# A change to a kernel

A Trainium2 kernel in Tile. Each change is traced through the code before it is run; then its result is given, and at the end why.

## The inputs

From the reference program:

~~~python
D_MODEL = 1024
BATCH = 1
SEQ = 1024
DEPTH = 1
N_META = 16
CHUNK = 64
META_PAD = (-N_META) % CHUNK
GLA_H = 4
GLA_DK = D_MODEL // 2 // GLA_H
GLA_DV = D_MODEL // GLA_H
GLA_LR = 16
GLA_TAU = 16.0
ML_H = 4
ML_DK = D_MODEL // 2 // ML_H
ML_DV = D_MODEL // ML_H
ML_CONV = 4
ML_F_BIAS = 3.0
D_FF = ((8 * D_MODEL // 3) + 127) // 128 * 128
FFN_CONV = 3
EPS = 1e-6
GLA_QK = GLA_H * GLA_DK
GLA_V = GLA_H * GLA_DV
ML_QK = ML_H * ML_DK
ML_V = ML_H * ML_DV
IN_SIZES = (GLA_QK, GLA_QK, GLA_V, GLA_V, GLA_LR,
            ML_QK, ML_QK, ML_V, ML_V, ML_H, ML_H,
            D_MODEL, D_MODEL)
N_IN = sum(IN_SIZES)
kernel_name = 'hybrid_gla_mlstm_convffn_meta'
_drawn_inputs = setup_inputs
def setup_inputs(seed: int = 0) -> dict:
    key = jax.random.key(seed)
    ks = jax.random.split(key, 24)
    nrm = lambda k, shape, s: jax.random.normal(k, shape, jnp.float32) * s
    f_off = sum(IN_SIZES[:10])
    b_in = nrm(ks[4], (DEPTH, N_IN), 0.02)
    b_in = b_in.at[:, f_off:f_off + ML_H].add(ML_F_BIAS)
    return {
        'x': jax.random.normal(ks[0], (BATCH, SEQ, D_MODEL), jnp.float32),
        'meta': nrm(ks[1], (N_META, D_MODEL), 1.0),
        'norm_mix': 1.0 + nrm(ks[2], (DEPTH, D_MODEL), 0.02),
        'w_in': nrm(ks[3], (DEPTH, D_MODEL, N_IN), D_MODEL ** -0.5),
        'b_in': b_in,
        'gla_w_gate': nrm(ks[5], (DEPTH, GLA_LR, GLA_QK), GLA_LR ** -0.5),
        'gla_b_gate': nrm(ks[6], (DEPTH, GLA_QK), 0.02),
        'gla_norm': 1.0 + nrm(ks[7], (DEPTH, GLA_DV), 0.02),
        'ml_conv_w': nrm(ks[8], (DEPTH, ML_CONV, 2 * ML_QK), ML_CONV ** -0.5),
        'ml_conv_b': nrm(ks[9], (DEPTH, 2 * ML_QK), 0.02),
        'ml_norm': 1.0 + nrm(ks[10], (DEPTH, ML_V), 0.02),
        'w_branch_gla': nrm(ks[11], (DEPTH, GLA_V, D_MODEL), GLA_V ** -0.5),
        'w_branch_ml': nrm(ks[12], (DEPTH, ML_V, D_MODEL), ML_V ** -0.5),
        'w_out': nrm(ks[13], (DEPTH, D_MODEL, D_MODEL), D_MODEL ** -0.5),
        'norm_ffn': 1.0 + nrm(ks[14], (DEPTH, D_MODEL), 0.02),
        'ffn_w_up': nrm(ks[15], (DEPTH, D_MODEL, 2 * D_FF), D_MODEL ** -0.5),
        'ffn_conv_w': nrm(ks[16], (DEPTH, FFN_CONV, 2 * D_FF), FFN_CONV ** -0.5),
        'ffn_conv_b': nrm(ks[17], (DEPTH, 2 * D_FF), 0.02),
        'ffn_w_down': nrm(ks[18], (DEPTH, D_FF, D_MODEL), D_FF ** -0.5),
        'norm_final': 1.0 + nrm(ks[19], (D_MODEL,), 0.02),
    }
def setup_inputs(seed=0):
    import zlib
    import numpy as np
    out = dict(_drawn_inputs(seed))
    spreads = {}
    factors = {'norm_mix': 3.16,
     'gla_b_gate': 8.0,
     'gla_norm': 8.0,
     'ml_conv_b': 64.0,
     'ml_norm': 64.0,
     'norm_ffn': 11.501,
     'ffn_conv_b': 11.531,
     'norm_final': 8.065}
    for name, (base, spread) in spreads.items():
        noise = np.random.default_rng([zlib.crc32(name.encode()), seed]).standard_normal(out[name].shape)
        drawn = base * np.exp(spread * noise) if base else spread * noise
        out[name] = __import__('jax').numpy.asarray(drawn.astype(out[name].dtype))
    for name, factor in factors.items():
        out[name] = (out[name] * factor).astype(out[name].dtype)
    return out
~~~

## The kernel

This version passes the check below. Parts that the changes do not touch are left out, as marked.

~~~python
from contextlib import ExitStack, nullcontext
from itertools import chain, islice
import concourse.bass as bass
import concourse.tile as tile
from concourse import mybir
from concourse._compat import with_exitstack
from concourse.masks import make_identity
F32 = mybir.dt.float32
F32R = mybir.dt.float32r
U8 = mybir.dt.uint8
AF = mybir.ActivationFunctionType
OP = mybir.AluOpType
PSUM = bass.MemoryType.PSUM
DRAM = bass.MemoryType.DRAM
P = 128
# ... lines 16 to 18 left out
T = NM + SEQ
# ... lines 20 to 22 left out
NC = SEQ // P
H = 4
DV = 256
FF = 2816
NJ = FF // P
# ... lines 28 to 38 left out
def hybrid_kernel(ctx, tc, x, meta, norm_mix, w_in, b_in, gla_w_gate, gla_b_gate, gla_norm,
# ... lines 40 to 44 left out
    w_bg, w_bm, w_o, w_up, w_dn = w_branch_gla[0], w_branch_ml[0], w_out[0], ffn_w_up[0], ffn_w_down[0]
# ... lines 46 to 48 left out
    def hp(n):
        return tc.high_priority(offset=max(1, min(n, tc.cur_priority - floor[0])))
# ... lines 51 to 53 left out
    wp = wctx.enter_context(tc.tile_pool(name="wp", bufs=3))
# ... lines 55 to 77 left out
    def prep(src, shape, name):
        raw = wp.tile(shape, F32, name="wr_" + name, tag="wr", bufs=2)
        for c, ap in src if isinstance(src, list) else [(slice(None), src)]:
            nc.sync.dma_start(raw[:, :, c], ap)
        wH = wp.tile(shape, F32R, name="wH_" + name, tag="wH")
        wL = wp.tile(shape, F32R, name="wL_" + name, tag="wL")
        nc.scalar.activation(wH, raw, AF.Copy)
        nc.vector.tensor_tensor(wL, raw, wH.bitcast(F32), OP.subtract)
# ... lines 86 to 88 left out
    def wsrc(w, k0, nk, n0, n):
        return w[k0 * P:(k0 + nk) * P, n0:n0 + n].rearrange("(k p) n -> p k n", p=P)
    class Units:
        def __init__(self):
            self.specs, self.got, self.done, self.limit, self.close, self.after = [], {}, 0, 1 << 30, (), None
        def add(self, *spec):
            self.specs.append(spec)
            return len(self.specs) - 1
        def get(self, u, ahead=2):
            while self.done <= min(u + ahead, len(self.specs) - 1, max(u, self.limit)):
                shut = self.done in self.close
                with hp(1 if self.done < 3 or shut else PRI_W), tc.issue_after(self.after) if shut else nullcontext():
# ... lines 101 to 105 left out
    PRI_W, PRI_E, PRI_Q, PRI_D, PRI_N, PRI_RAW = 2500, 2500, 600, 600, 400, 100
    U = Units()
    U.limit = 5
    def proj_cm(u, thirds, base, evac, kouter=False):
        wH, wL = U.get(u, 2 if u > 2 else 0)
        if kouter:
            pts = [ps.tile([P, 512], F32, name=f"pj{u}_{t0}", tag="pj", bufs=3) for t0, n in thirds]
            for k in range(NK):
# ... lines 114 to 117 left out
                if k == NK - 1:
                    with hp(PRI_E):
# ... lines 120 to 123 left out
        for t0, n in thirds:
# ... lines 125 to 133 left out
            with hp(PRI_E):
                evac(pt[:, :n], t0, n)
            yield 12 * n * COL
    def together(*gens):
        gens = list(gens)
        while gens:
            for g in list(gens):
                try:
                    w = next(g)
# ... lines 143 to 146 left out
    def proj_v(us, bB, slot, lo, done=lambda c, pt: None, groups=tuple((c,) for c in range(NC + 1))):
        for u in us:
            U.get(u)
        w0 = U.got[us[0]][0]
        ks, n = w0.shape[1], w0.shape[2]
        at = [(us[k // ks], k % ks) for k in range(NK)]
        pts = {}
        def bank(c):
            pts[c] = ps.tile([P, 512], F32, name=f"pv{us[0]}_{c}", tag="pj", bufs=3)
# ... lines 156 to 163 left out
        def evac(c):
            pt = pts.pop(c)
            with hp(PRI_E):
# ... lines 167 to 183 left out
    def u_cm(w, n0, name):
        return U.add(wsrc(w, 0, NK, n0, P), [P, NK, P], name)
    def u_v(n0, name):
        return [U.add(wsrc(w_in, 4 * g, 4, n0, DV), [P, 4, DV], f"{name}{g}") for g in range(2)]
# ... lines 188 to 204 left out
    def v_units(s):
# ... lines 206 to 209 left out
        for k0, nk in ((0, 3), (3, 3), (6, 2)):
            parts = [(slice(0, DV), wsrc(w_in, k0, nk, O_GV, DV))]
            parts += [(slice(DV + p0, DV + p0 + n), wsrc(w_in, k0, nk, off, n)) for p0, off, n in SMALL]
            uv[0].append(U.add(parts, [P, nk, DV + NS], f"gv0_{k0}"))
# ... lines 214 to 234 left out
    def rows(dst, ap, off, n):
        small.append((dst, bass.AP(tensor=ap.tensor, offset=ap.offset + off, ap=[[P, n], [1, P]])))
# ... lines 237 to 239 left out
    at, nrow = [], 0
    for ap, off, n in segs:
        rows(va[nrow:nrow + n, :], ap, off, n)
        at.append(nrow)
# ... lines 244 to 247 left out
    for p0, off, n in SMALL:
        small.append((bsm[p0:p0 + n], bass.AP(tensor=b_in.tensor, offset=b_in.offset + off, ap=[[1, n], [1, 1]])))
# ... lines 250 to 273 left out
    def norm_x(i):
# ... lines 275 to 278 left out
        junk = xs.tile([P, D], F32, name=f"xj{i}", tag="of", bufs=1)
        nc.scalar.activation(junk[:n, :D], xt[:n, :D], AF.Square, accum_out=ss[:n])
        with hp(40):
# ... lines 282 to 287 left out
        for g in range(2):
# ... lines 289 to 293 left out
            for j in range(4):
                k = 4 * g + j
                turned.append(nc.tensor.transpose(tp[:, j, :n], xt[:n, k * P:(k + 1) * P], ident[:n, :n]))
# ... lines 297 to 304 left out
    def idle(n, w=256):
        with tc.issue_after(turned[-1].ins) if turned else nullcontext():
# ... lines 307 to 312 left out
    for g in range(2):
        turned.append(nc.tensor.matmul(gmix[:, 512 * g:512 * (g + 1)], ones, grow[:, 512 * g:512 * (g + 1)], start=True, stop=True))
# ... lines 315 to 341 left out
    def masks(pool):
# ... lines 343 to 351 left out
        for b in (16, 8, 4, 2, 1):
# ... lines 353 to 355 left out
            for odd in range(2):
                half = mf[:, 64 * odd:64 * odd + 64].rearrange("p (n w) -> p n w", w=b)
                for base, sg in (((P - 1) * odd, -1), (b - 1 - (P - 1) * odd, 1)):
                    nc.gpsimd.affine_select(out=half, in_=half, compare_op=OP.is_ge, fill=0.0, base=base,
# ... lines 360 to 403 left out
    def v_early():
# ... lines 405 to 425 left out
        def done(c, pt):
            z = zs[c] = gp.tile([P, NS], F32, name=f"z{c}", tag="z", bufs=6)
            with hp(PRI_E):
# ... lines 429 to 450 left out
    def gate_rows():
        t = gp.tile([P, 2, NA], F32R, name="wg0", tag="oB").rearrange("p a b -> p (a b)")[:NM, :1024]
        raw, lo = t[:, :512].bitcast(F32), t[:, 512:]
        nc.sync.dma_start(raw, gla_w_gate[0])
        nc.scalar.activation(wg[:NM], raw, AF.Copy)
        nc.scalar.activation(wg[2 * NM:], raw, AF.Copy)
        nc.vector.tensor_tensor(lo, raw, wg[:NM].bitcast(F32), OP.subtract)
        nc.sync.dma_start(wg[NM:2 * NM].bitcast(F32), lo.bitcast(F32))
        n, w = 26, T // 26
        at = lrs[4:8].rearrange("h (a b) -> h a b", b=w)
# ... lines 461 to 475 left out
    def load_r(s):
        heads[s]["r"] = []
        for j in range(2):
            r = hd.tile([P, T], F32, name=f"r{s}_{j}", tag="r", bufs=2)[:, :NP]
            nc.sync.dma_start(r, rdr[2 * s + j])
            heads[s]["r"].append(r)
# ... lines 482 to 546 left out
    def post(s, o, om, sc, ncols):
# ... lines 548 to 552 left out
        if s < 3:
            ahead[s + 1].append(level(s + 1, 2))
# ... lines 555 to 575 left out
            oH = hd.tile([P, T], F32R, name=f"oH{s}_{j}", tag=("of", "oH")[j], bufs=1)[:, :NP]
# ... lines 577 to 585 left out
    def decay(s):
        la = wtile(f"la{s}")
        pre = []
        for t0, n in TH_ALL:
            pt = ps.tile([P, 512], F32, name=f"pre{s}_{t0}", tag="s", bufs=3)
            decays["pre"] = nc.tensor.matmul(pt[:, :n], wg[:, P * s:P * (s + 1)], raw_s[:3 * NM, t0:t0 + n], start=True, stop=True)
            pre.append((pt[:, :n], slice(t0, t0 + n)))
# ... lines 593 to 596 left out
        if s == 0:
            with tc.issue_after(last.ins):
                last = nc.scalar.add_instruction(mybir.InstLoadActFuncSet(act_func_set_id=EXP_LN, name=nc.get_next_instruction_name()))
        with tc.issue_after(last.ins):
# ... lines 601 to 605 left out
    def level(s, b, between=None):
# ... lines 607 to 636 left out
        with tc.issue_after(between().ins) if between else nullcontext():
# ... lines 638 to 641 left out
    def gla(s):
# ... lines 643 to 647 left out
        Ac = [An[:, c // 2, :] if c % 2 else A[:, c, :] for c in range(NC)]
        def scores_diagonal():
            for g in range(2):
# ... lines 651 to 654 left out
                mark = nc.vector.copy_predicated(An if g else A.rearrange("p (i c) t -> p i c t", c=2)[:, :, 0, :],
                                                 lmask[0][:, None, :].to_broadcast([P, 4, P]), pt)
            return mark
        def turn():
            pt = ps.tile([P, 4, P], F32, name=f"sct{s}", tag="s", bufs=3)
            nc.tensor.matmul(pt, flip, A.rearrange("p (i c) t -> p i c t", c=2)[:, :, 1, :], start=True, stop=True)
# ... lines 661 to 666 left out
        def scores_large(pk, b):
            m = 64 // b
            pt = products(pk, b)
            for c in range(2):
                A2 = An if c else A.rearrange("p (i c) t -> p i c t", c=2)[:, :, 0, :]
# ... lines 672 to 675 left out
        def scores_small(pk, b):
            pt = products(pk, b)
            dst = A.rearrange("p (i c) (n h w) -> p i (c n) h w", c=2, h=2, w=b)[:, :, :, 1, :]
# ... lines 679 to 685 left out
        for b in LEVELS[len(pks):]:
            pks.append(level(s, b, (lambda: scores_small(pks.pop(0), b // 4)) if b > 2 else None))
# ... lines 688 to 694 left out
        def rows_step(mark):
            with tc.issue_after(mark.ins), tc.issue_after(diagonal.ins):
                next(rows, None)
# ... lines 698 to 702 left out
        be = hd.tile([P, NC + 1], F32, name=f"be{s}", tag="be", bufs=2)
# ... lines 704 to 709 left out
        with tc.issue_after(small[0].ins):
# ... lines 711 to 724 left out
        with tc.issue_after(diagonal.ins):
            nc.vector.tensor_tensor(qh[:, :SEQ], qh[:, :SEQ], qv, OP.mult)
        KT = hd.tile([P, T], F32, name=f"KT{s}", tag="of", bufs=1)
# ... lines 728 to 771 left out
        for c2 in range(NC // 2):
# ... lines 773 to 775 left out
            for i in range(2):
                c = 2 * c2 + i
                st.append(S)
                if c < NC - 1:
                    Sn = state(f"S{s}_{c}")
                    with hp(PRI_E):
# ... lines 782 to 804 left out
        for w in post(s, o, om[:, :DV], sc, [cc(C_GN + j) for j in range(2)]):
            yield w
            next(rows, None)
        for _ in rows:
            yield 0.5
    def mlstm(s):
# ... lines 811 to 814 left out
        MB = hd.tile([P, T], F32, name=f"MB{s}", tag="raw", bufs=1)
# ... lines 816 to 824 left out
        kc = conv(hh["k"], 4 + h, "A", f"kc{s}")
# ... lines 826 to 828 left out
        with tc.issue_after(decays["rows"].ins):
# ... lines 830 to 841 left out
        KT = hd.tile([P, T], F32, name=f"KT{s}", tag="of", bufs=1)
# ... lines 843 to 930 left out
    for p in range(2):
        n = (W0, W1)[p]
        for kk in range(2):
# ... lines 934 to 937 left out
            ra, rc, t12 = temp("ra", "oA", 2), temp("rc", "oB"), temp("t12", "SB")
            t34 = temp("t34", "A22")
# ... lines 940 to 942 left out
            nc.vector.tensor_tensor(t12[:, 0], rc[:, 0], ra[:, 0], OP.subtract)
            nc.vector.tensor_tensor(t34[:, 0], rc[:, 1], rc[:, 0], OP.subtract)
            nc.vector.tensor_tensor(t12[:, 1], rc[:, 1], t12[:, 0], OP.subtract)
            nc.vector.tensor_tensor(t34[:, 1], ra[:, 1], t12[:, 1], OP.subtract)
            for r0, t in ((0, t12), (8, t34)):
# ... lines 948 to 958 left out
    psG = psG_ctx.enter_context(tc.tile_pool(name="psG", bufs=1, space=PSUM, reuse_waits="tile"))
# ... lines 960 to 965 left out
    def block_weights(q):
        off = GP[q][0]
        rg = wp.tile([P, NK, P], F32, name=f"gg{q}", tag="wr", bufs=2)
        nc.sync.dma_start(rg, wsrc(w_in, 0, NK, off, P))
        ru = wp.tile([P, NK, P], F32, name=f"gu{q}", tag="wr", bufs=2)
        nc.sync.dma_start(ru, wsrc(w_in, 0, NK, off + P, P))
# ... lines 972 to 991 left out
        nc.sync.dma_start(g_raw, wsrc(w_in, 4, 4, off + P, P))
# ... lines 993 to 1011 left out
    def gate_piece(q, p):
        n, at = (W0, W1)[p], W0 * p
        V, X, Y, Z = (psG.tile([P, 512], F32, name=f"g{b}{q}_{p}", tag=f"{b}{p}") for b in "VXYZ")
# ... lines 1015 to 1018 left out
        u2 = g_u2[:, p, :n]
# ... lines 1020 to 1023 left out
        gate_product(X, q, p, "A11", "B11", True, True)
        with hp(PRI_E):
            nc.scalar.activation(g1, V[:, :n], AF.Copy)
            first.append(nc.vector.tensor_tensor(g1, X[:, :n], g1, OP.add))
# ... lines 1028 to 1031 left out
        gate_product(X, q, p, "S2", "T2", False, True)
        with hp(PRI_E):
            nc.scalar.activation(u2, X[:, :n], AF.Copy)
            nc.vector.tensor_tensor(e2, Y[:, h2], u2[:, h2], OP.add)
# ... lines 1036 to 1039 left out
        with hp(PRI_E):
            nc.vector.tensor_tensor(e1, Y[:, h2], u2[:, h2], OP.add)
            nc.vector.tensor_tensor(g2, Z[:, :n], u2, OP.add)
# ... lines 1043 to 1056 left out
    def weights_step(q):
        if q < len(GP):
            with hp(PRI_W if q == 0 else 1), tc.issue_after(first[0].ins) if q == 1 else nullcontext():
                next(gw[q])
# ... lines 1061 to 1063 left out
    V_PRODUCTS = {1: {"X": ("B11", "A11"), "V": ("B21", "A12"), "Y": ("T1", "S1"), "Z": ("T3", "S3")},
                  2: {"X": ("T2", "S2"), "Y": ("B22", "S4"), "Z": ("T4", "A22")}}
    V_OPS, V_BIAS, V_OUT, V_U2, V_RAW = {}, {}, {}, {}, {}
    def v_fetch(i):
# ... lines 1068 to 1073 left out
        raw = wp.tile([P, 2, 2 * DV], F32, name=f"vr{i}", tag="wr", bufs=2)
        nc.sync.dma_start(raw, w_in[:, off:off + 2 * DV].rearrange("(h k p) n -> p h k n", h=2, p=P)[:, :, k])
        a11, a12, a21, a22 = raw[:, 0, :DV], raw[:, 1, :DV], raw[:, 0, DV:], raw[:, 1, DV:]
        t = gp.tile([P, 2, DV], F32, name=f"vs{i}", tag="SA")
        h, l = (wp.tile([P, 4, DV], F32R, name=f"v{x}{i}", tag="w" + x) for x in "HL")
        def split(j, src):
            n = src.shape[1]
            nc.scalar.activation(h[:, j:j + n], src, AF.Copy)
            nc.vector.tensor_tensor(l[:, j:j + n], src, h[:, j:j + n].bitcast(F32), OP.subtract)
        nc.vector.tensor_tensor(t[:, 0], a21, a22, OP.add)
        if ph == 1:
            nc.vector.tensor_tensor(t[:, 1], a11, a21, OP.subtract)
            split(0, raw[:, :, :DV])
            names = ("A11", "A12", "S1", "S3")
            split(2, t)
            V_OPS[i] = {x: (h[:, j], l[:, j]) for j, x in enumerate(names)}
        else:
            nc.vector.tensor_tensor(t[:, 0], t[:, 0], a11, OP.subtract)
            nc.vector.tensor_tensor(t[:, 1], a12, t[:, 0], OP.subtract)
            split(0, t)
            split(2, raw[:, :, DV:])
            V_OPS[i] = {x: (h[:, j], l[:, j]) for j, x in enumerate(("S2", "S4", "A21", "A22"))}
            V_RAW[i] = raw[:, :, :DV]
    def v_product(i, t, b):
# ... lines 1098 to 1108 left out
        for j, (a, w) in enumerate(((xh, wh), (xh, wl), (xl, wh))):
            opens = ph == 1 and k == 0 and j == 0
            with tc.issue_after(V_OPEN[b, t % 2].ins) if opens and t > 1 else nullcontext():
# ... lines 1112 to 1115 left out
    def v_meta(i):
# ... lines 1117 to 1120 left out
        with hp(1):
            nc.scalar.activation(m[:, 0:2], V_RAW[i], AF.Copy)
            nc.vector.tensor_tensor(m[:, 2:4], V_RAW[i], m[:, 0:2].bitcast(F32), OP.subtract)
        for h in range(2):
            c0 = 48 * (4 * h + k)
            for a, ws in enumerate(((m[:, h], m[:, 2 + h]), V_OPS[i][("A21", "A22")[h]])):
                for j, w in enumerate(ws):
                    opens = k == 0 and h == 0 and j == 0
                    with tc.issue_after(V_OPEN["m"].ins) if opens and a else nullcontext():
# ... lines 1130 to 1136 left out
    def v_first(s, t):
        tag, bufs = (("oA", 2), ("oA", 2), ("oB", 1), ("A22", 1))[t]
        o = V_OUT[s, t] = gp.tile([P, 2, 2, DV], F32, name=f"vo{s}_{t}", tag=tag, bufs=bufs)
        bias = V_BIAS[s][:, :DV]
        with hp(PRI_E):
            nc.vector.tensor_tensor(o[:, 0, 0], v_bank("X", t), bias, OP.add)
# ... lines 1143 to 1145 left out
    def v_second(s, t):
        o = V_OUT[s, t]
        with hp(PRI_E):
            u = V_U2[s]
            nc.vector.tensor_tensor(u, v_bank("X", t).unsqueeze(1).to_broadcast([P, 2, DV]),
# ... lines 1151 to 1156 left out
    def v_meta_out(s):
        pt = V_BANKS["m"]
        lo = gp.tile([NM, 2 * DV], F32, name=f"vlo{s}", tag="SA")
        with hp(PRI_E):
# ... lines 1161 to 1168 left out
    for q in range(len(GP)):
        for p in range(2):
            g = gate_piece(q, p)
            next(g)
            if p == 1:
                weights_step(q + 1)
            next(g)
            if p == 1:
                weights_step(q + 1)
            if behind:
                next(behind)
# ... lines 1180 to 1183 left out
            if q == 0 and p == 1:
                with tc.issue_after(last.ins):
                    masks(gp)
            next(g)
            behind = g
    next(behind)
    gate_store(len(GP) - 1)
    i = 0
    while i < len(V_STEPS):
# ... lines 1193 to 1197 left out
        with hp(1):
# ... lines 1199 to 1212 left out
        with hp(1):
# ... lines 1214 to 1224 left out
    hd = heads_ctx.enter_context(tc.tile_pool(name="hd", bufs=1, side="right", reuse_waits="tile"))
    ps = heads_ctx.enter_context(tc.tile_pool(name="ps", bufs=1, space=PSUM, reuse_waits="tile"))
    for tag, w, n in (("oH", T, 1), ("of", T, 1), ("k1", T + 3, 1), ("junk", DV, 1), ("om", DV + 1, 1), ("raw", T, 1),
                      ("r", T, 2), ("S", DV + 1, 4), ("w", T, 5)):
        for i in range(n):
            t = hd.tile([P, w], F32R if tag == "raw" else F32, name=f"{tag}_{i}", tag=tag, bufs=n)
            if tag == "raw":
                raw_s, raw_f = t, t.bitcast(F32)
                with hp(PRI_RAW):
# ... lines 1234 to 1243 left out
    A = hd.tile([P, NC, P], F32, name="A", tag="A", bufs=1)
    nc.gpsimd.memset(A, 0.0)
    tcol = hd.tile([P, NC + 1, 4, 4], F32, name="tcol")
    side, credit, gap = [], 0.0, 5.0
    def advance():
        nonlocal gap
        while side:
            s, n, gen = side[0]
            try:
                next(gen)
# ... lines 1254 to 1277 left out
    def branch_gla(j):
# ... lines 1279 to 1285 left out
        for k, i in order:
# ... lines 1287 to 1290 left out
            if k == NK - 1:
                with hp(PRI_E):
# ... lines 1293 to 1298 left out
    for s in range(8):
        if s == 0:
            decay(0)
        side.append([s, 0, (gla if s < 4 else mlstm)(s)])
        if s == 0:
            kq1 = kq_proj(1)
            with tc.issue_after(decays["pre"].ins):
                w1 = next(kq1)
# ... lines 1307 to 1339 left out
    r2 = r2_ctx.enter_context(tc.tile_pool(name="r2", bufs=1, side="right", reuse_waits="tile"))
# ... lines 1341 to 1344 left out
    uo = [[[U.add(wsrc(w_o, 4 // w * g, 4 // w, DV * c, DV * w), [P, 4 // w, DV * w], f"wo{i}{m}{g}") for g in range(2 * w)]
           for m, (c, w) in enumerate(SPAN[i])] for i in range(2)]
    def prod3(u, X, kouter, name, between=None):
# ... lines 1348 to 1352 left out
        XH, XL = X
# ... lines 1354 to 1369 left out
    for p in "HL":
# ... lines 1371 to 1373 left out
        for i in range(3):
            U.after = nc.sync.dma_start(t[i][:, :, :NP].bitcast(F32), osc["m", p][2 * i:2 * i + 2].rearrange("k p n -> p k n")).ins
    for k in (6, 7):
        for p in "HL":
            U.after = nc.sync.dma_start(om_[p][k].bitcast(F32), osc["m", p][k]).ins
    U.close = ubm[2:3]
    om_ = om_["H"], om_["L"]
    for j in range(n_bg):
        U.after = nc.sync.dma_start(yg[j], ysc[j]).ins
    second_gates = {}
    def load_gate(j):
# ... lines 1385 to 1389 left out
        with hp(100):
            U.after = nc.sync.dma_start(t, gsc["b"][j]).ins
# ... lines 1392 to 1395 left out
    for j in range(n_bg, NK):
        pt = prod3(ubg[j], og, False, "bg")
        with hp(PRI_E):
            nc.vector.tensor_tensor(th(yg[j]), pt, th(yg[j]), OP.mult)
    r1_ctx.close()
    ry = mix_ctx.enter_context(tc.tile_pool(name="ry", bufs=1, reuse_waits="tile"))
# ... lines 1402 to 1419 left out
    def down_sums(k, raw, t, hl=None):
        nc.sync.dma_start(raw, w_dn2[:, :, k, :])
        nc.vector.tensor_tensor(t[:, 0:2], raw[:, :, 512:], raw[:, 0].rearrange("p (a n) -> p a n", n=512), OP.subtract)
        nc.vector.tensor_tensor(t[:, 2], raw[:, 1, 512:], t[:, 0], OP.subtract)
        nc.vector.tensor_tensor(t[:, 3], raw[:, 1, :512], t[:, 2], OP.subtract)
        nc.sync.dma_start(wts[k], t)
        if hl:
            for i, src in enumerate((raw[:, :, :512], t[:, 0:2])):
# ... lines 1428 to 1435 left out
    for j in range(NK):
        sb = second_gates.pop(j)
        def merge(i, pt):
            with hp(PRI_E):
# ... lines 1440 to 1446 left out
        with hp(PRI_E):
# ... lines 1448 to 1450 left out
            for _ in range((0, 2, 1, 1, 0, 0, 0, 0)[j]):
                k = next(sums)
                raw, t = (ry.tile([P, 2048], F32, name=f"ws{p}{k}", tag=f"R{p}{(3, 1)[k % 2]}") for p in "HL")
                hl = [ry.tile([P, 4, 512], F32R, name=f"wsp{p}", tag=f"R{p}1") for p in "HL"] if k < KS else None
                with hp(1), tc.issue_after(U.after):
                    down_sums(k, raw.rearrange("p (h n) -> p h n", h=2), t.rearrange("p (q n) -> p q n", q=4), hl)
        with hp(PRI_E if j == NK - 1 else 1):
# ... lines 1458 to 1464 left out
    psF = ctx.enter_context(tc.tile_pool(name="psF", bufs=1, space=PSUM, reuse_waits="tile"))
    hacc = []
    for t in range(NC + 1):
# ... lines 1468 to 1472 left out
        hacc.append(a)
    gffn = wp.tile([P, T], F32, name="gffn", tag="gst", bufs=1)[:, :D]
    nc.sync.dma_start(gffn, rowb(norm_ffn, 0, D))
    hsc = dram.tile([NC, P, D], F32, name="hsc")
    hss = const.tile([P, NC + 1, 4], F32, name="hss", tag="hss")
    nc.vector.memset(hss, 0.0)
    W0, W1 = 258, 256
    spare = {}
    Br, Bt = {}, {}
    def pieces(i):
        for p in "HL":
            if i:
                r = [ry.tile([P, 8, W1], F32R, name=f"B{p}{b}", tag=f"R{p}{b}") for b in range(4)]
                spare[p] = r[3][:, 4:, :].rearrange("p a (b n) -> p (a b) n", n=P)
            else:
                r = [r2.tile([P, n, W0], F32R, name=f"C{p}{b}", tag=f"O{p}{b}")
                     for b, n in (("0", 8), ("1", 8), ("2", 8), ("3a", 4))]
            Bt[p, i], Br[p, i] = r[:2], r[2:]
# ... lines 1491 to 1497 stand in the diff
            nc.sync.dma_start(hsc[t - 1], hacc[t][:, :D])
        v = const.tile([P, 1], F32, name=f"hv{t}", tag="hv", bufs=2)
        nc.scalar.activation(hss[:, t, :], hss[:, t, :], AF.Identity, bias=epsb, accum_out=v)
        rs = const.tile([P, 1], F32, name=f"hr{t}", tag="hr", bufs=2)
        nc.gpsimd.tensor_tensor(rs, v, mhalf, OP.pow)
        hn = r2.tile([P, T], F32, name=f"hn{t}", tag="hn", bufs=1)[:, :D]
        if t in FULL:
            nc.vector.scalar_tensor_tensor(hn[:n], hacc[t][:n, :D], rs[:n], gffn[:n], OP.mult, OP.mult)
        else:
            nc.scalar.activation(hn[:n], hacc[t][:n, :D], AF.Copy, scale=rs[:n])
        return hn
    def norm2b(t, hn):
        n = 2 if t == 0 else P
        if t:
            hT[t] = r2.tile([P, NK, 130], F32, name=f"hT{t}", tag=f"Y{t - 1}")
            if t == 5:
                nc.vector.memset(hT[5][:, :, 0:2], 0.0)
        for g in range(2):
            tp = psF.tile([P, 4, P], F32, name=f"htp{t}_{g}", tag=("Y1", "Z1")[g])
# ... lines 1517 to 1519 left out
            dst = hT[t][:, 4 * g:4 * g + 4, 2:130] if t else halo[:, 4 * g:4 * g + 4, :]
            if t in FULL:
                nc.scalar.activation(dst, tp[:, :, :n], AF.Copy)
            else:
                for j in range(4):
                    nc.scalar.activation(dst[:, j], tp[:, j, :n], AF.Copy, scale=cc(C_GF + 4 * g + j))
        if t == 0:
            nc.vector.tensor_copy(hT[1][:, :, 0:2], halo)
    halves = []
    def combos(i):
        p, c0 = i // 2, 128 * (i % 2) + (2 if i == 1 else 0)
        o, w = (0, 130) if i == 0 else (2, 128)
        A, B = hT[1 + i][:, :, o:130], hT[5 + i][:, :, o:130]
        def whole():
            return [r2.tile([P, 8, 130], F32, name=f"T{g}_{i}", tag=f"O{p_}3b")[:, :, :w] for g, p_ in ((12, "H"), (34, "L"))]
        def split(dst, r0, src):
            h, l = (dst[q, p][r0 // 8][:, r0 % 8:r0 % 8 + src.shape[1], c0:c0 + w] for q in "HL")
            nc.scalar.activation(h, src, AF.Copy)
            parts.append(nc.vector.tensor_tensor(l, src, h.bitcast(F32), OP.subtract))
        if i == 3:
            t = r2.tile([P, T], F32, name=f"Ta_{i}", tag="hn", bufs=1)[:, :SEQ].rearrange("p (a k t) -> p a k t", a=2, k=4)
            a12, a34 = t[:, 0], t[:, 1]
        else:
            t12, t34 = whole()
            a12, a34 = t12[:, 0:4], t34[:, 0:4]
        split(Br, 0, A)
        nc.vector.tensor_tensor(a12, B[:, 0:4], A[:, 0:4], OP.subtract)
        split(Bt, 0, a12)
        nc.vector.tensor_tensor(a34, B[:, 4:8], B[:, 0:4], OP.subtract)
        split(Bt, 8, a34)
        yield
        if i == 3:
# ... lines 1552 to 1557 stand in the diff
        yield
    nth = 0
    PAIRS = {}
    def prep_pair(q):
        late = nc.gpsimd if q > 2 else nc.vector
        rg = wp.tile([P, NK, P], F32, name=f"rg{q}", tag="wr", bufs=2)
        nc.sync.dma_start(rg, wsrc(w_up, 0, NK, P * q, P))
        ru = wp.tile([P, NK, P], F32, name=f"ru{q}", tag="wr", bufs=2)
        nc.sync.dma_start(ru, wsrc(w_up, 0, NK, FF + P * q, P))
        sa = r2.tile([P, NK, P], F32, name=f"SA{q}", tag="Y2" if q else "Y0")
        sb = r2.tile([P, NK, P], F32, name=f"SB{q}", tag="Y4")
        def split(src, h, l, eng=nc.vector):
            nc.scalar.activation(h, src, AF.Copy)
            eng.tensor_tensor(l, src, h.bitcast(F32), OP.subtract)
        def two(src, name):
            nonlocal nth
            nth += 1
            if nth % 4 == 0:
                h, l = spare["H"], spare["L"]
            else:
                h, l = (wp.tile([P, NK, P], F32R, name=f"{p}{name}_{q}", tag="w" + p) for p in "HL")
            split(src, h, l)
            return [(h[:, 4 * i:4 * i + 4], l[:, 4 * i:4 * i + 4]) for i in range(2)]
        a = PAIRS[q] = {}
        a["A11"], a["A12"] = two(rg, "A1")
        yield
        nc.vector.tensor_tensor(sa[:, 0:4], ru[:, 0:4], ru[:, 4:8], OP.add)
        nc.vector.tensor_tensor(sa[:, 4:8], rg[:, 0:4], ru[:, 0:4], OP.subtract)
        a["S1"], a["S3"] = two(sa, "SA")
        yield
        late.tensor_tensor(sb[:, 0:4], sa[:, 0:4], rg[:, 0:4], OP.subtract)
        late.tensor_tensor(sb[:, 4:8], rg[:, 4:8], sb[:, 0:4], OP.subtract)
# ... lines 1590 to 1602 stand in the diff
        src, r0 = BLOCK[bname]
        n = (W0, W1)[p]
        for k in range(4):
            bh, bl = (src[x_, p][(r0 + k) // 8][:, (r0 + k) % 8, :] for x_ in "HL")
            for j, (a, b) in enumerate(((aH, bh), (aH, bl), (aL, bh))):
                mm = nc.tensor.matmul(out[:, :n], a[:, k, :], b, start=start and k == 0 and j == 0,
                                      stop=stop and k == 3 and j == 2, skip_group_check=True)
        return mm
    def piece(q, p):
        n = (W0, W1)[p]
        V, X, Y, Z = (psF.tile([P, 512], F32, name=f"{b}{q}_{p}", tag=f"{b}{p}") for b in "VXYZ")
        if q not in us:
            us[q] = [r2.tile([P, T], F32, name=f"ug{q}", tag="Y5"), r2.tile([P, T], F32, name=f"uu{q}", tag="Y0")] \
                if q % 2 == 0 else [r2.tile([P, T], F32, name=f"u{i}{q}", tag=f"O{p_}3b") for i, p_ in enumerate("HL")]
            us[q].append(spare["u2"])
        ug, uu, u2 = us[q]
        u2 = u2[:, p, :n]
        g1, g2 = (u[:, W0 * p:W0 * p + n] for u in (ug, uu))
        e1, e2 = (u[:, 514 + 256 * p:770 + 256 * p] for u in (ug, uu))
        h2 = slice(n - 256, n)
        with tc.issue_after(ends[0].ins) if (q, p) == (0, 1) else nullcontext():
            product(V, q, p, "A12", "B21", True, True)
            product(X, q, p, "A11", "B11", True, True)
        with hp(PRI_E):
            nc.scalar.activation(g1, V[:, :n], AF.Copy)
            nc.vector.tensor_tensor(g1, X[:, :n], g1, OP.add)
        yield
        product(Y, q, p, "S1", "T1", True, True)
        product(Z, q, p, "S3", "T3", True, True)
# ... lines 1632 to 1638 stand in the diff
        product(Y, q, p, "S4", "B22", False, True)
        ends.append(product(Z, q, p, "A22", "T4", False, True))
        with hp(PRI_E):
            nc.vector.tensor_tensor(e1, Y[:, h2], u2[:, h2], OP.add)
            nc.vector.tensor_tensor(g2, Z[:, :n], u2, OP.add)
        yield
    def gate_pair(q):
        cv = []
        if q >= KH:
            old = r2.tile([P, 2, 512], F32, name=f"old{q}", tag="hn", bufs=1)
            for i, slot in enumerate((2, 4)):
                (nc.gpsimd if q == NJ - 1 else nc.sync).dma_start(old[:, i].rearrange("p (r c) -> p r c", r=2), ad[q - KH][:, :, slot])
        for i, (u, tag) in enumerate(zip(us[q], ("Y6", "Y3"))):
            jj = q + NJ * i
            y = r2.tile([P, T], F32, name=f"cv{q}_{i}", tag=tag)[:, :SEQ]
            nc.scalar.activation(y, u[:, 2:NP], AF.Identity, bias=fc[:, 3, jj:jj + 1], scale=fc[:, 2, jj:jj + 1])
            for j in (1, 0):
                nc.vector.scalar_tensor_tensor(y, u[:, j:SEQ + j], fc[:, j, jj:jj + 1], y, OP.mult, OP.add)
            cv.append(y)
# ... lines 1658 to 1671 left out
            put(k, 6, a2)
            nc.vector.tensor_tensor(old[:, 0], a2, old[:, 0], OP.subtract)
            nc.vector.tensor_tensor(old[:, 1], a2, old[:, 1], OP.add)
            s4 = r2.tile([P, 512], F32, name=f"s4_{q}", tag="yM")
            nc.vector.tensor_tensor(s4, a1, old[:, 0], OP.subtract)
            put(k, 5, old[:, 0])
            put(k, 0, old[:, 1])
            put(k, 7, s4)
    hn = []
    def spare_row():
        t = wp.tile([P, T], F32, name="u2raw", tag="gst", bufs=1)
        spare["u2"] = t[:, :2 * W0].rearrange("p (a b) -> p a b", b=W0)
        spare["raw"] = t[:, 2 * W0:2 * W0 + 512].rearrange("p (k n) -> p k n", n=P)
    def second_norm():
        u, a = hn.pop(0)
        norm2b(u, a)
        if u in (5, 7):
            pieces((u - 5) // 2)
        if u > 4:
# ... lines 1691 to 1696 stand in the diff
        pc, hf, t0 = (t - 1) % 4 // 2, (t - 1) // 4, 128 * ((t - 1) % 2)
        for k in ks:
            wH, wL = U.got[us_[k // n_k]]
            if t:
                yh, yl = (y_rows(p, pc, k)[:, hf, t0:t0 + P] for p in "HL")
                terms = ((yh, wH), (yh, wL), (yl, wH))
            else:
                yk = yM[:, 34 * k:34 * k + P]
                terms = ((yk, wH), (yk, wL))
            for i, (a, b) in enumerate(terms):
                nc.tensor.matmul(pt[:, :wide], a, b[:, k % n_k, :],
                                 start=(k == 0 and i == 0), stop=(k == NK - 1 and i == len(terms) - 1))
    def out_sum(pt, t, n, w):
        m, wide = 2 if t == 0 else P, DV * w
        with hp(PRI_E):
            h = hacc[t][:m, DV * n:DV * n + wide]
            nc.vector.tensor_tensor(h, pt[:m, :wide], h, OP.add)
            if t == 0:
                lo = r2.tile([P, T], F32, name=f"hlo{n}", tag="OL3b")[:2, :wide]
# ... lines 1716 to 1725 left out
        return psF.tile([P, 512], F32, name=f"po{n}_{t}", tag=tag)
    PO = ("X1", "V0", "X0", "Y0", "Z0", "V1")
    for tag in ("X1", "V0", "X0", "Y1", "Z1", "V1", "Y0", "Z0"):
        psF.tile([P, 512], F32, name=f"b{tag}", tag=tag)
    def normed():
        for t in (1, 0, 5, 2, 6):
            with hp(PRI_N):
                hn.append((t, norm2a(t)))
# ... lines 1734 to 1742 left out
    for i, m, group in plan:
# ... lines 1744 to 1752 left out
                pass
        pts = []
        for t in group:
            pts.append(po_bank(m, t, PO[npo % 6]))
            npo += 1
        for ks in cuts:
            for _ in range(1 if i == 0 and ks[0] % 2 == 0 and 4 * m + ks[0] // 2 < 7 else 0):
                k = next(sums)
                raw, t = (r2.tile([P, 2048], F32, name=f"ws{p}{k}", tag=f"O{p}{k % 3}") for p in "HL")
                with tc.issue_after(last.ins):
                    down_sums(k, raw.rearrange("p (h n) -> p h n", h=2), t.rearrange("p (q n) -> p q n", q=4))
            U.get(us_[ks[0] // n_k])
            for t, pt in zip(group, pts):
                out_product(pt, t, us_, ks, w)
                if ks[-1] == NK - 1:
                    out_sum(pt, t, n, w)
                next(later, None)
        if i and m > 1:
# ... lines 1771 to 1777 stand in the diff
        if q < NJ:
            next(preps[q])
    with hp(PRI_W):
# ... lines 1781 to 1787 stand in the diff
            g = piece(q, 1 - p if q == NJ - 1 else p)
            if q == 0 and p == 0:
                next(g)
# ... lines 1791 to 1796 stand in the diff
                next(halves[1])
# ... lines 1798 to 1803 stand in the diff
                if p == 1:
                    with tc.issue_after(parts[-1].ins) if q == 0 else nullcontext():
                        prep_step(q + 1)
                if half == 0:
                    next(g)
            if behind:
                next(behind)
            if p == 0:
                prep_step(q)
                if q < NJ - 1:
                    gate_pair(q - 1)
                prep_step(q + 1)
            next(g)
            behind = g
            if q == NJ - 1 and p == 0:
                next(behind)
                behind = None
                gate_pair(q - 1)
    next(behind)
    splits_a = []
    steps = [(r, ph, k) for r in range(2) for ph in (1, 2) for k in range(KH)]
    PRODUCTS = {1: {"X": ("A11", "B11"), "Y": ("S1", "T1"), "Z": ("S3", "T3"), "V": ("A12", "B21")},
                2: {"X": ("S2", "T2"), "Y": ("S4", "B22"), "Z": ("A22", "T4")}}
    ring, slots = {}, [0]
# ... lines 1828 to 1831 left out
    def split_w(raw, n):
# ... lines 1833 to 1835 left out
        nc.scalar.activation(h, raw, AF.Copy)
        splits.append(nc.vector.tensor_tensor(l, raw, h.bitcast(F32), OP.subtract))
# ... lines 1838 to 1840 left out
    def fetch(i, tile):
# ... lines 1842 to 1868 left out
        h = r2.tile([P, 4, 256], F32R, name=f"aH{i}", tag="Y1") if i == 0 else wp.tile([P, 4, 256], F32R, name=f"aH{i}", tag="wH")
# ... lines 1870 to 1872 left out
        splits_a.append(nc.vector.tensor_tensor(l, a[:, :n], h.bitcast(F32), OP.subtract).ins)
# ... lines 1874 to 1897 left out
    with hp(PRI_D):
        open_ring()
        places = iter(("Y2", "Y4", "wr", "wr", "Y5", "Y2", "Y0", "Y4", "wr", "wr", "Y5", "Y2", "Y0", "Y4", "wr", "wr"))
        def first_tile():
            tag = next(places)
            return wp.tile([P, D], F32, name=f"first{i}", tag=tag, bufs=2) if tag == "wr" else \
# ... lines 1904 to 1907 left out
    for group in ((0, 1), (2,), (3,), (4,), (5,)):
        for p in (1, 0) if 0 in group else (0, 1):
            for i in group:
                for b in PRODUCTS[1]:
                    down(i, p, b)
        with hp(PRI_D):
            for i in [i + 3 for i in group if i + 3 < FIRST]:
                fetch(i, first_tile)
        if 0 in group:
            with tc.issue_after(splits[GATE_AT].ins):
                gate_pair(NJ - 1)
    r2_ctx.close()
    dp = ctx.enter_context(tc.tile_pool(name="dp", bufs=1, side="right", reuse_waits="tile"))
# ... lines 1921 to 1926 left out
    def open_acc(t):
        acc[t] = dp.tile([P, D], F32, name=f"acc{t}", tag="acc", bufs=8)
        with hp(PRI_D):
            nc.sync.dma_start(acc[t], hsc[t])
    def add(t, n, src):
        h = acc[t][:, 512 * n:512 * n + 512]
        with hp(200):
            return nc.vector.tensor_tensor(h, src, h, OP.add)
    def half_square(t, n):
        h = slice(512 * n, 512 * n + 512)
        junk = dp.tile([P, 512], F32, name=f"sq{t}{n}", tag="u2", bufs=2)
# ... lines 1938 to 1948 left out
    def finish(t, rs=None):
# ... lines 1950 to 1953 left out
        done.append(t)
# ... lines 1955 to 1964 left out
        nc.scalar.activation(a, a, AF.Copy, scale=rs)
        queue.dma_start(o, a)
    def first_half(r, p):
        t = 2 * r + p
        add(t, 0, banks["X", p])
# ... lines 1970 to 1972 left out
    def u2_of(r, p):
        u2 = dp.tile([P, 512], F32, name=f"u2_{r}{p}", tag="u2", bufs=2)
        with hp(200):
            nc.scalar.activation(u2, banks["X", p], AF.Copy)
        return u2
    AHEAD = 2
    fetched = FIRST
    def ahead(i):
        nonlocal fetched
        while fetched < min(i + 1 + AHEAD, len(steps)):
            j = fetched
            with hp(PRI_D):
# ... lines 1985 to 1987 left out
    while i < len(steps):
# ... lines 1989 to 1997 left out
        if r == 0 and ph == 2 and k == 0:
            with hp(PRI_D):
# ... lines 2000 to 2010 left out
        for p in range(2):
            t = 2 * r + p
            if last and p:
                for b in PRODUCTS[ph]:
                    for j in range(tail):
                        down(i + j, p, b)
                    if b == "X":
                        u2 = u2_of(r, p)
                        add(t + 4, 1, u2)
                        add(t, 1, u2)
                        add(t + 4, 0, u2)
                        sq71 = half_square(t + 4, 1)
                        with tc.issue_after(sq71.ins):
                            scale_weighed(t - 1, 0, rs2, nc.sync)
                    elif b == "Y":
# ... lines 2026 to 2028 left out
                        with tc.issue_after(y_sum.ins):
                            weighed = weigh(t + 4, 1)
                    else:
                        with tc.issue_after(weighed.ins):
                            z_sum = add(t + 4, 0, banks[b, p])
                        with tc.issue_after(mean_of[t].ins):
                            half_square(t + 4, 0)
                        rs7 = rstd_final(t + 4)
                        with tc.issue_after(z_sum.ins):
                            finish_half(t + 3, 0, rs6)
                            prior = finish_half(t + 3, 1, rs6)
                        with tc.issue_after(prior.ins):
                            prior = finish_half(t, 1, rs3)
                        with tc.issue_after(mean_of[t + 4].ins):
                            scale_weighed(t, 0, rs3, nc.sync)
                            scale_weighed(t + 4, 1, rs7, nc.scalar)
                        with tc.issue_after(prior.ins):
# ... lines 2046 to 2053 left out
            else:
                u2 = u2_of(r, p)
                add(t, 1, banks["Y", p])
                add(t + 4, 0, banks["Z", p])
                for tt, n in ((t, 1), (t + 4, 1), (t + 4, 0)):
                    summed = add(tt, n, u2)
                if last:
                    with tc.issue_after(splits_a[-1]):
# ... lines 2062 to 2064 left out
                    with tc.issue_after(summed.ins):
# ... lines 2066 to 2082 left out
def kernel(**inputs):
# ... lines 2084 to 2090 left out
    for name in _INS:
        a = _np.ascontiguousarray(inputs[name])
        arrays[f"in_{name}_dram"] = a
        args.append(nc.dram_tensor(f"in_{name}_dram", a.shape, _mybir.dt.from_np(a.dtype), kind="ExternalInput").ap())
    for i, (shape, dtype) in enumerate(_OUTS):
        dt = _mybir.dt.from_np(_np.dtype(dtype))
        args.append(nc.dram_tensor(f"out_{i}_dram", shape, dt, kind="ExternalOutput").ap())
# ... lines 2098 to 2101 left out
~~~

## The check

Each version is built for the chip and then run in the instruction-level simulator with its race detector on. The run must end, and the outputs must be finite and agree with the reference within bounds. A version can fail by a data race, a semaphore race, a deadlock, NaN or inf, wrong values, a read of memory that it has not written, or a refusal by the build. The simulator fills memory that was never written with NaN and refuses most reads of bytes that still belong to an earlier tile. Tile gives a tile its slot at its first write; tiles of one tag take their slots in the order in which the code first writes them, while other ready work may be reordered; a deadlock over slots is found when the kernel is built. The race detector takes semaphore waits and drains, with what follows from them, as order. Queue order serves between TensorE's matmuls and transposes, except in the row-tile case below; on another engine it does not order a compute instruction's write after an earlier compute instruction's read, whatever the distance. It also counts as data races, when nothing orders them, two engines on one PSUM bank and 32-partition quadrant, reads included; two matmuls from different row tiles of one tiling mode into one bank and quadrant; and two Pool instructions in which different Q7 cores both read or both write the same 16 partitions, the cores being counted from each operand's start partition. A wait on an engine's compute instruction covers its earlier compute instructions. Most reads of SBUF or PSUM bytes last written under another tensor's name are refused, padding included.

## Change 1, to the kernel above

~~~diff
--- before.py
+++ after.py
@@ -1491,7 +1491,7 @@
     halo = const.tile([P, NK, 2], F32, name="halo")
     hT = {}
     parts = []
-    FULL = (7, 8)
+    FULL = (3, 7, 8)
     def norm2a(t):
         n = 2 if t == 0 else P
         if t:
@@ -1552,6 +1552,7 @@
             t12, t34 = whole()
         nc.vector.tensor_tensor(t12[:, 4:8], B[:, 4:8], a12, OP.subtract)
         split(Bt, 4, t12[:, 4:8])
+        yield
         split(Br, 8, B[:, 4:8])
         nc.vector.tensor_tensor(t34[:, 4:8], A[:, 4:8], t12[:, 4:8], OP.subtract)
         split(Bt, 12, t34[:, 4:8])
@@ -1590,13 +1591,14 @@
         a["S2"], a["S4"] = two(sb, "SB")
         yield
         raw = spare["raw"]
-        nc.sync.dma_start(raw, wsrc(w_up, 4, 4, FF + P * q, P))
+        with hp(PRI_W if q == 0 else 1):
+            nc.sync.dma_start(raw, wsrc(w_up, 4, 4, FF + P * q, P))
         t = r2.tile([P, NK, P], F32R, name=f"A22_{q}", tag="Y1") if q < NJ - 1 else \
             wp.tile([P, NK, P], F32R, name=f"A22_{q}", tag="wH")
         a["A22"] = t[:, 0:4], t[:, 4:8]
         split(raw, *a["A22"], late)
         yield
-    us, evens, ends = {}, [], []
+    us, evens, ends, raised = {}, [], [], []
     BLOCK = {"B11": (Br, 0), "B21": (Br, 4), "B22": (Br, 8), "T1": (Bt, 0), "T2": (Bt, 4), "T3": (Bt, 8), "T4": (Bt, 12)}
     def product(out, q, p, aname, bname, start, stop):
         aH, aL = PAIRS[q][aname]
@@ -1632,7 +1634,7 @@
         yield
         product(X, q, p, "S2", "T2", False, True)
         with hp(PRI_E):
-            nc.scalar.activation(u2, X[:, :n], AF.Copy)
+            raised.append(nc.scalar.activation(u2, X[:, :n], AF.Copy))
             nc.vector.tensor_tensor(e2, Y[:, h2], u2[:, h2], OP.add)
             evens.append(nc.vector.tensor_tensor(e2, Z[:, h2], e2, OP.add))
         yield
@@ -1691,6 +1693,7 @@
             halves.append(combos(u - 5))
             next(halves[-1])
             if u < 7:
+                next(halves[-1])
                 next(halves.pop())
     def out_product(pt, t, us_, ks, w):
         n_k, wide = 4 // w, DV * w
@@ -1771,7 +1774,7 @@
             if m == 2 and group[0] in FOUR[2:]:
                 second_norm()
             if m == 3 or group[0] in FOUR[:2]:
-                with hp(PRI_E):
+                with hp(PRI_E if group[0] == 8 else PRI_N):
                     hn.append((group[0], norm2a(group[0])))
     preps = [prep_pair(q) for q in range(NJ)]
     def prep_step(q):
@@ -1781,7 +1784,6 @@
         for _ in range(3):
             prep_step(0)
     spare_row()
-    prep_step(0)
     behind = None
     for q in range(NJ):
         for p in range(2):
@@ -1791,6 +1793,8 @@
                 second_norm()
                 next(g)
                 next(g)
+                with tc.issue_after(raised[-1].ins):
+                    prep_step(0)
                 second_norm()
                 with tc.issue_after(evens[-1].ins):
                     next(halves[0])
@@ -1798,6 +1802,8 @@
                 next(g)
                 with tc.issue_after(parts[-1].ins):
                     prep_step(1)
+                    for half in halves:
+                        next(half)
                 continue
             next(g)
             for half in range(2):
~~~

### Trace

1. The diff, hunk by hunk.
 - `FULL` gains 3. It affects `hn3` (tag "hn"), `gffn` (tag "gst") and `hT[3]` (tag "Y2").
 - `combos` gets a new `yield` after `split(Bt, 4, ...)`. It touches `T12_i`/`T34_i` (tags "OH3b"/"OL3b"), `Br` and `Bt`.
 - In `prep_pair`, the DMA into `spare["raw"]` gets `hp(...)`.
 - A list `raised` is created, and `piece` appends the `u2` copy to it.
 - `second_norm` gets one more `next(halves[-1])` for u < 7.
 - The priority of `norm2a` in the plan loop becomes `PRI_N` except for group 8.
 - The fourth `prep_step(0)` moves from before the q loop into it, under `issue_after(raised[-1].ins)`.
 - After `prep_step(1)`, a loop `for half in halves: next(half)` runs under `issue_after(parts[-1].ins)`.

2. `FULL = (3, 7, 8)`. `norm2a(3)` now runs `scalar_tensor_tensor` on VectorE with `gffn[:n]`, n = 128. `norm2b(3)` evacuates with a plain Copy, so the `cc(C_GF + ...)` scale is replaced by the row weight `rowb(norm_ffn, 0, D)`, applied once. `gffn` is written by its DMA before any `norm2a`. Is it still live? The next tile of tag "gst" is `u2raw`, made in `spare_row()`, and the printed plan-loop calls of `norm2a` stand before that call. This hunk is sound.

3. Yield counts in `combos`. It now has three yields: after `split(Bt, 8, a34)`, after `split(Bt, 4, ...)`, and at the end. For u = 5 and 6, `second_norm` runs `next(halves[-1])` twice and `next(halves.pop())` once, three in all. Both run to the end, as before. `pieces(0)` at u = 5 precedes them.

4. For u = 7 and u = 8 only one `next` runs in `second_norm`, and the objects stay in `halves`. Which is first? `pieces((u - 5) // 2)` at u = 7 creates `Br[p, 1]` and `Bt[p, 1]`, which both combos(2) and combos(3) use, so u = 7 comes first. Then `halves[0]` is combos(2) and `halves[1]` is combos(3).

5. The moved `prep_step(0)`. Steps 1 to 3 of prep 0 give A11/A12, S1/S3 and S2/S4. Step 4 gives A22. In `piece(0, 0)`, the first three `next(g)` use A12, A11, S1, S3 and S2. A22 is read only in the fourth, after the moved call. The `issue_after(raised[-1].ins)` edge binds the ScalarE copy of the split to the `u2` copy, which does not need A22, so no cycle arises there. `A22_0` takes "Y1" after `hT[2]`, whose last reader, combos(1), is complete. `spare["raw"]` is written by its DMA under the same tile name before the split reads it.

6. The trip q = 0, p = 0 in code order after the third `next(g)`: `prep_step(0)`, `second_norm()` for u = 8 (combos(3) part 1), then `next(halves[0])`, which is combos(2) part 2 only, then `next(halves[1])`, which is combos(3) part 2 only. Next come `next(g)`, `prep_step(1)` and the new loop: combos(2) part 3, then combos(3) part 3.

7. Temporaries of combos(2). In part 1, `t12, t34 = whole()` gives `T12_2` (tag "OH3b") and `T34_2` (tag "OL3b"). Part 2 writes `t12[:, 4:8]` of `T12_2` and splits it. Part 3 runs `nc.vector.tensor_tensor(t34[:, 4:8], A[:, 4:8], t12[:, 4:8], OP.subtract)`, which still reads `T12_2`. `T12_2` therefore cannot be released before part 3 of combos(2).

8. Temporaries of combos(3). Part 1 uses `Ta_3` under tag "hn". After the first yield, `t12, t34 = whole()` makes `T12_3`, tag "OH3b". Its first write, `nc.vector.tensor_tensor(t12[:, 4:8], B[:, 4:8], a12, OP.subtract)`, is in part 2. The pool is `r2`, opened with `bufs=1`, so tag "OH3b" has one slot. `T12_3` must wait for the release of `T12_2`, that is, for part 3 of combos(2).

9. Question: can the scheduler simply run part 3 of combos(2) first, although it stands later in the code? Without an added edge its inputs would allow it: `hT[3]`, `hT[7]` and `T12_2` are ready. The new loop, however, stands inside `with tc.issue_after(parts[-1].ins):`. The expression is evaluated on entry. The last append to `parts` then comes from `next(halves[1])`: the VectorE subtract of `split(Bt, 4, t12[:, 4:8])` in combos(3). `next(g)` between them appends to `ends`, not to `parts`, and the split inside `prep_pair` appends nothing.

10. The edges. `issue_after` adds an edge to that VectorE subtract from every VectorE instruction of the block, the `t34[:, 4:8]` subtract of combos(2) part 3 among them. That subtract must follow the combos(3) subtract, which reads `T12_3`, whose first write needs the only "OH3b" slot, which `T12_2` holds until the `t34[:, 4:8]` subtract has run. The cycle closes: part 3 of combos(2) → `parts[-1]` → write of `T12_3` → release of `T12_2` → part 3 of combos(2).

11. Did the old order avoid this? There `next(halves[0])` ran parts 2 and 3 of combos(2) together, before `next(halves[1])` first wrote `T12_3`. The release stood ahead of the new tile, and only `prep_step(1)` lay behind `parts[-1]`. The new yield has moved the last read of `T12_2` past the first write of `T12_3`, and the edge removes the freedom to reorder.

12. Remaining places, briefly. `prep_step(1)` has nth = 4 and writes `spare["H"]`/`spare["L"]`, rows 4 to 7 of `r[3]`, while the delayed `split(Br, 8, ...)` writes rows 0 to 3: disjoint. `SA1` (tag "Y2") is written first in prep 1's second step, after the last code read of `hT[3]`. The priority hunk alters only order among ready work. `piece(0, 1)` reads `Br`/`Bt` p = 1 after all three parts in code order.

13. Weighing: the one fault found is the slot cycle on "OH3b". It depends on no timing, because every edge in it is fixed: one buffer, last reader, first write, and the added edge on the same engine. It would appear when the schedule is formed at build, ahead of any value being computed. The forecast is a deadlock.

Verdict before the run: it deadlocks (chance of passing: 4 in 100).

### Result

The version deadlocked.

~~~text
DeadlockException: Deadlock detected!
Tile ringH0_17651 (needed by I-17661, InstDMACopy from kernel.py::1860) is waiting for a slot of tag 'RH0' of pool 'ry' (bufs=1); all of that tag's slots are held by BH0_12333.
Tile rg2_12795 (needed by I-12796, InstDMACopy from kernel.py::1565) is waiting for a slot of tag 'wr' of pool 'wp' (bufs=2); all of that tag's slots are held by rg1_12594, ru1_12596.
Tile ringL0_17655 (needed by I-17662, InstDMACopy from kernel.py::1860) is waiting for a slot of tag 'RL0' of pool 'ry' (bufs=1); all of that tag's slots are held by BL0_12337.
Tile A22_1_12776 (needed by I-12777, InstActivation from kernel.py::1571) is waiting for a slot of tag 'Y1' of pool 'r2' (bufs=1); all of that tag's slots are held by A22_0_12535.
Tile T12_3_12563 (needed by I-12565, InstTensorTensor from kernel.py::1553) is waiting for a slot of tag 'OH3b' of pool 'r2' (bufs=1); all of that tag's slots are held by T12_2_12341.
Tile X1_1_12821 (needed by I-12836, InstMatmult from kernel.py::1610) is waiting for a slot of tag 'X1' of pool 'psF' (bufs=1); all of that tag's slots are held by X0_1_12613.
If the tiles on a line above must be live at the same time, raise bufs= for their tag or give some of them another tag.
  line 2104, in kernel: with _tile.TileContext(nc) as tc:
~~~

## Trying a fix

Step 10 found this cycle: the message's T12_3_12563, written at line 1553, waits for tag OH3b (bufs=1), held by T12_2_12341. Finishing combos(2) before `next(halves[1])` frees the slot, while combos(3) part 3 stays deferred behind `prep_step(1)`, as the change wants.

~~~diff
--- before.py
+++ after.py
@@ -1799,10 +1799,10 @@
                 with tc.issue_after(evens[-1].ins):
                     next(halves[0])
+                    next(halves[0])
                 next(halves[1])
                 next(g)
                 with tc.issue_after(parts[-1].ins):
                     prep_step(1)
-                    for half in halves:
-                        next(half)
+                    next(halves[1])
                 continue
             next(g)
~~~

The last reader of `T12_2` now stands before the first write of `T12_3` and outside the `parts[-1]` block. Each combos object still advances three times, and `T34_3` follows `T34_2`. The remaining edge for combos(3) part 3 points back to its own part 2. The risk left is a second cycle behind the moved `prep_step(0)` or the changed `norm2a` priorities, partly on left-out lines; none appears in the printed order. Chance of passing: 88 in 100.

The patched version passed the check.

The run confirms that the slot cycle is gone and no second fault stopped the check; the patched version was not run on a chip. The patch cures the fault by order. It gives up the later place of combos(2) part 3, which again runs before `prep_step(1)`; only combos(3) part 3 stays delayed. Taking the delayed loop out of the `issue_after(parts[-1].ins)` block is another place to mend, untested. No hunk was tested alone.

## Why change 1 failed

The deciding rule joins two things: the code's `issue_after` gives an edge to each same-engine instruction of its block, and a one-buffer tag gives its next tile no slot until the last use of the tile before. The first kernel was protected because one `next(halves[0])` ran everything in combos(2) that follows its first `yield`, before `next(halves[1])` made the next tile of that tag.

On a chip. The build stops while the instructions are being ordered, so no program exists and nothing reaches a chip.

The trace in hindsight. The trace's forecast was right, and by the right cause; steps 8 to 10 decided it. Recounted, these hold: three yields against three `next` calls for u of 5 and 6, `nth` at 4 for prep 1, and rows 4 to 7 against 0 to 3 in `r[3]`.

Step 2, on `gffn`'s liveness, rests partly on plan lines that are left out. The order of u 7 before 8 in step 4 is inferred from `pieces`; the message agrees with it. The patched version keeps the moved `prep_step(0)`, the added `yield` and the delayed `split(Br, 8, ...)` of combos(3), so the check accepts these together.

To carry over. When a new `yield` delays a temporary's last read, check whether any code first writes a tile of the same one-buffer tag in between. Then check whether an `issue_after` around the delayed part, or any other dependency, makes that read wait for an instruction that needs that later tile.
